# A change to a kernel

A Trainium2 kernel in Tile for eight cores. Each change is traced through the code before it is run; then its result is given, and at the end why.

## The inputs

From the reference program:

~~~python
D_MODEL = 1024
BATCH = 1
SEQ = 512
DEPTH = 1
DEC_BATCH = 1
DEC_SEQ = 2048
PAST_LEN = 128
HEAD_DIM = 64
DIFF_HEADS = D_MODEL // (4 * HEAD_DIM)
DIFF_VDIM = 2 * HEAD_DIM
DIFF_WIDTH = DIFF_HEADS * DIFF_VDIM
SWA_HEADS = D_MODEL // (2 * HEAD_DIM)
SWA_KV_HEADS = SWA_HEADS // 4
SWA_GROUP = SWA_HEADS // SWA_KV_HEADS
SWA_WIDTH = SWA_HEADS * HEAD_DIM
MIX_WIDTH = DIFF_WIDTH + SWA_WIDTH
WINDOW = 128
BLOCK = 128
QBLOCK = 128
N_EXPERTS = 16
EXPERT_FF = 1024
CAPACITY_FACTOR = 2
ROPE_THETA = 10000.0
EPS = 1e-6
W_DQ = DIFF_HEADS * 2 * HEAD_DIM
W_DK = DIFF_HEADS * 2 * HEAD_DIM
W_DV = DIFF_WIDTH
W_SQ = SWA_HEADS * HEAD_DIM
W_SK = SWA_KV_HEADS * HEAD_DIM
W_SV = SWA_KV_HEADS * HEAD_DIM
IN_WIDTH = W_DQ + W_DK + W_DV + W_SQ + W_SK + W_SV
kernel_name = "hymba_diff_band_gqa_expert_choice_encoder"
_drawn_inputs = setup_float32
def setup_float32(seed: int = 0) -> dict:
    key = jax.random.key(0)
    ks = jax.random.split(key, 24)
    f32 = jnp.float32
    nrm = lambda k, shape, s: jax.random.normal(k, shape, f32) * s
    gain = lambda k, shape: 1.0 + 0.05 * jax.random.normal(k, shape, f32)
    return {
        "x_prompt": nrm(ks[0], (BATCH, SEQ, D_MODEL), 1.0),
        "x_sample": nrm(ks[1], (DEC_BATCH, DEC_SEQ, D_MODEL), 1.0),
        "attn_norm": gain(ks[2], (DEPTH, D_MODEL)),
        "w_in": nrm(ks[3], (DEPTH, D_MODEL, IN_WIDTH), D_MODEL ** -0.5),
        "diff_q_norm": gain(ks[4], (DEPTH, HEAD_DIM)),
        "diff_k_norm": gain(ks[5], (DEPTH, HEAD_DIM)),
        "lambda_q1": nrm(ks[6], (DEPTH, HEAD_DIM), 0.1),
        "lambda_k1": nrm(ks[7], (DEPTH, HEAD_DIM), 0.1),
        "lambda_q2": nrm(ks[8], (DEPTH, HEAD_DIM), 0.1),
        "lambda_k2": nrm(ks[9], (DEPTH, HEAD_DIM), 0.1),
        "diff_subln": gain(ks[10], (DEPTH, DIFF_VDIM)),
        "swa_q_norm": gain(ks[11], (DEPTH, HEAD_DIM)),
        "swa_k_norm": gain(ks[12], (DEPTH, HEAD_DIM)),
        "swa_sink": nrm(ks[13], (DEPTH, SWA_HEADS), 0.5),
        "w_out": nrm(ks[14], (DEPTH, MIX_WIDTH, D_MODEL), MIX_WIDTH ** -0.5),
        "ffn_norm": gain(ks[15], (DEPTH, D_MODEL)),
        "w_router": nrm(ks[16], (DEPTH, D_MODEL, N_EXPERTS), D_MODEL ** -0.5),
        "w_gate": nrm(ks[17], (DEPTH, N_EXPERTS, D_MODEL, EXPERT_FF), D_MODEL ** -0.5),
        "w_up": nrm(ks[18], (DEPTH, N_EXPERTS, D_MODEL, EXPERT_FF), D_MODEL ** -0.5),
        "w_down": nrm(ks[19], (DEPTH, N_EXPERTS, EXPERT_FF, D_MODEL), EXPERT_FF ** -0.5),
    }
def setup_float32(seed=0):
    import zlib
    import numpy as np
    out = dict(_drawn_inputs(seed))
    spreads = {}
    factors = {'lambda_q1': 87.24,
     'lambda_k2': 100.924,
     'swa_q_norm': 6.672,
     'swa_k_norm': 8.0,
     'swa_sink': 8.0,
     'lambda_k1': 3.313}
    for name, (base, spread) in spreads.items():
        noise = np.random.default_rng([zlib.crc32(name.encode()), seed]).standard_normal(out[name].shape)
        drawn = base * np.exp(spread * noise) if base else spread * noise
        out[name] = __import__('jax').numpy.asarray(drawn.astype(out[name].dtype))
    for name, factor in factors.items():
        out[name] = (out[name] * factor).astype(out[name].dtype)
    return out
def setup_inputs():
    return {k: jnp.asarray(v).astype(jnp.bfloat16) for k, v in setup_float32(0).items()}
~~~

## The kernel

This version passes the check below. Parts that the changes do not touch are left out, as marked.

~~~python
import math
from contextlib import ExitStack
from itertools import chain
import numpy as np
import ml_dtypes
import concourse.bass as bass
from concourse import mybir
BF = mybir.dt.bfloat16
F32 = mybir.dt.float32
I32 = mybir.dt.int32
F32R = mybir.dt.float32r
ALU = mybir.AluOpType
ACT = mybir.ActivationFunctionType
AX = mybir.AxisListType
AXES = ("core_a", "core_b", "hbm")
NEG = -1.0e30
EPS = 1e-6
SAFE = 40.0 / 8.0
FAR = 20480.0
LAM_INIT = 0.8 - 0.6 * math.exp(0.0)
def input_shard_spec():
    return {
        "x_prompt": (None, AXES, None),
        "x_sample": (None, AXES, None),
        "w_gate": (None, AXES, None, None),
        "w_up": (None, AXES, None, None),
        "w_down": (None, AXES, None, None),
    }
def _tables():
# ... lines 30 to 34 left out
    for m in range(128):
        if m % 64 < 32:
            rot[m + 32, m] = -1.0
        else:
            rot[m - 32, m] = 1.0
    iota = np.broadcast_to(np.arange(128, dtype=f32), (128, 128))
# ... lines 41 to 51 left out
    cc = np.zeros((128, 2, 2, 7), f32)
# ... lines 53 to 64 left out
    t["cg"] = np.concatenate([rst2, drow.reshape(128, 48), qt, lt], 1).astype(f32)
    t["tloc"] = tl.astype(f32).copy()
    inv = 1.0 / (10000.0 ** (np.arange(0, 64, 2, dtype=f32) / 64))
    fr = inv[(p % 64) % 32].astype(f32)
# ... lines 69 to 88 left out
def kernel(tc, ins, outs):
    nc = tc.nc
    V, S, G, T, SY = nc.vector, nc.scalar, nc.gpsimd, nc.tensor, nc.sync
    GROUPS = [list(range(8))]
# ... lines 93 to 96 left out
    def open_pool(stack, name, bufs=1, side="left"):
        return stack.enter_context(tc.sbuf_pool(name=name, bufs=bufs, side=side, reuse_waits="tile"))
    def psA(dt=F32):
        return psum.tile([128, 1024 if dt == F32 else 2048], dt, name="psA", tag="A", bufs=2)
    def psB(dt=F32):
        return psum.tile([128, 512 if dt == F32 else 1024], dt, name="psB", tag="B", bufs=2)
    def psC(dt=F32):
        return psum.tile([128, 512 if dt == F32 else 1024], dt, name="psC", tag="C", bufs=2)
# ... lines 105 to 113 left out
    TT = [128, 128, 64]
    xin = p1.tile([128, 3, 1024], BF, name="xin")
    wo = p1.tile([128, 8, 1024], BF, name="wo")
    mixs = p1.tile([128, 4, 320], BF, name="mixs")
    mixd = p1.tile([128, 8, 160], BF, name="mixd")
    mixp = p1.tile([128, 4, 64], BF, name="mixp")
    def wtile(nm):
        return wpool.tile([128, 8, 1024], BF, name=nm, tag="w", bufs=3)
    big = [wtile("w_in0"), wtile("w_in1"), pj.tile([128, 8, 256], BF, name="w_in2")]
    def wi(k, a, n):
        return big[a // 1024][:, k, a % 1024:a % 1024 + n]
    xs, xp = ins["x_sample"], ins["x_prompt"]
    wiv = ins["w_in"][0].rearrange("(k p) c -> p k c", p=128)
    def const_h(nm):
        a = tabs[nm]
        return nc.inline_tensor(a, name="tb_" + nm), (BF if a.dtype == ml_dtypes.bfloat16 else F32), list(a.shape)
    def cload(nm, eng, pool=const):
        h, dt, shp = const_h(nm)
        tl = pool.tile(shp, dt, name="c_" + nm)
        eng.dma_start(out=tl[:], in_=h[:])
        return tl
    def cload_core(nm, pool=const):
        h, dt, shp = const_h(nm)
        tl = pool.tile(shp[1:], dt, name="c_" + nm)
        SY.dma_start(out=tl[:], in_=h[bass.ds(pid, 1)].rearrange("o p f -> (o p) f"))
        return tl
    grow = const.tile([16, 128], BF, name="grow")
    V.memset(grow[:], 0.0)
    gsub = const.tile([1, 128], BF, name="gsub")
    gnrm = const.tile([4, 64], BF, name="gnrm")
    SY.dma_start(out=xin[:, 0, :], in_=xs[0, 0:128])
    cb0 = cload("cb0", SY)
    ident, blk, rot = cb0[:, 0:128], cb0[:, 128:256], cb0[:, 256:384]
    SY.dma_start(out=xin[:, 1, :], in_=xs[0, 128:256])
    SY.dma_start(out=grow[0:8, :], in_=ins["attn_norm"][0].rearrange("(k p) -> k p", p=128))
    SY.dma_start(out=xin[0:64, 2, :], in_=xp[0])
    SY.dma_start(out=big[1][:, :, 0:512], in_=wiv[:, :, 1024:1536])
    for i, n in enumerate(["swa_k_norm", "swa_q_norm", "diff_k_norm", "diff_q_norm"]):
        SY.dma_start(out=gnrm[i:i + 1, :], in_=ins[n][0:1, :])
    SY.dma_start(out=gsub[:], in_=ins["diff_subln"][0:1, :])
    pid = SY.partition_id()
    cs = cload_core("cs", pj)
    for a, b in ((512, 1024), (0, 512)):
        SY.dma_start(out=big[a // 1024][:, :, a % 1024:a % 1024 + 512], in_=wiv[:, :, a:b])
    SY.dma_start(out=big[2][:], in_=wiv[:, :, 2048:2304])
    SY.dma_start(out=big[1][:, :, 512:1024], in_=wiv[:, :, 1536:2048])
# ... lines 160 to 162 left out
    lv = const.tile([128, 4, 64], BF, name="lv")
    for i, n in enumerate(["lambda_q1", "lambda_k1", "lambda_q2", "lambda_k2"]):
        G.dma_start(out=lv[:, i, :], in_=ins[n][0:1, :].to_broadcast([128, 64]))
    gqk = const.tile([1, 2, 64], BF, name="gqk")
    G.dma_start(out=gqk[:, 0, :], in_=ins["diff_q_norm"][0:1, :])
    G.dma_start(out=gqk[:, 1, :], in_=ins["diff_k_norm"][0:1, :])
    snk = const.tile([128, 12], BF, name="snk")
    G.dma_start(out=snk[:, 0:8], in_=ins["swa_sink"][0:1, :].to_broadcast([128, 8]))
    for x in range(2):
        V.tensor_copy(out=snk[64 * x:64 * x + 64, 8:12], in_=snk[64 * x:64 * x + 64, x:8:2])
    cf = cload("cf", G)
    jj, rst, ccnt = cf[:, 0:7], cf[:, 7:55], cf[:, 55:83]
    wr = const.tile([128, 8, 16], BF, name="wr")
    G.dma_start(out=wr[:], in_=ins["w_router"][0].rearrange("(k p) e -> p k e", p=128))
    fg = const.tile([128, 1024], BF, name="fg")
    G.dma_start(out=fg[:], in_=ins["ffn_norm"][0:1, :].to_broadcast([128, 1024]))
    base = const.tile([128, 1], F32, name="base")
    wov = ins["w_out"][0]
    W = {}
    def load_w(nm, e, tl, after=None):
        if after is not None:
            V.tensor_copy(out=tl[0:1, 0, 0:1], in_=after)
        SY.dma_start(out=tl[:], in_=ins["w_" + nm][0, e].rearrange("(k p) f -> p k f", p=128))
        W[nm, e] = tl
    epsc = const.tile([128, 1], F32, name="epsc")
    V.memset(epsc[:], EPS)
    eps2 = const.tile([128, 1], F32, name="eps2")
    V.memset(eps2[:], EPS * EPS)
    pg_ = psB(BF)
    T.transpose(out=pg_[:, 0:16], in_=grow[:], identity=ident[0:16, 0:16])
    gcol = const.tile([128, 16], F32, name="gcol")
    V.tensor_copy(out=gcol[:, 0:8], in_=pg_[:, 0:8])
    anorm = gcol[:, 0:8]
    def rsqrt(out, in_, scale, tmp):
        S.activation(out=tmp, in_=in_, func=ACT.Ln, scale=scale, bias=epsc[0:in_.shape[0]])
        S.activation(out=out, in_=tmp, func=ACT.Exp, scale=-0.5)
    ssx = pj.tile([128, 3], F32, name="ssx")
    V.memset(ssx[:], 1.0)
    rx = pj.tile([128, 3], F32, name="rx")
    tmpx = pj.tile([128, 3], F32, name="tmpx")
    xT = pj.tile([128, 8, 320], BF, name="xT")
    xL = pj.tile([128, 8, 320], BF, name="xL")
    for t in range(3):
        M = TT[t]
        ps = psB(BF).rearrange("p (k f) -> p k f", k=8)
        for k in range(8):
            T.transpose(out=ps[:, k, 0:M], in_=xin[0:M, t, 128 * k:128 * k + 128], identity=ident[0:M, 0:M])
        tm = wk.tile([128, 8, 128], F32, name="tm", bufs=2)
        V.tensor_tensor(out=tm[:, :, 0:M], in0=ps[:, :, 0:M], in1=anorm.unsqueeze(2).to_broadcast([128, 8, M]), op=ALU.mult)
        S.copy(out=xT[:, :, 128 * t:128 * t + M], in_=tm[:, :, 0:M])
        G.tensor_tensor(out=xL[:, :, 128 * t:128 * t + M], in0=tm[:, :, 0:M], in1=xT[:, :, 128 * t:128 * t + M], op=ALU.subtract)
    for t in range(3):
        M = TT[t]
        sqj = psA()
        S.activation(out=sqj[0:M, :], in_=xin[0:M, t, :], func=ACT.Square, accum_out=ssx[0:M, t:t + 1])
    rsqrt(rx[:], ssx[:], 1.0 / 1024, tmpx[:])
    ee = pj.tile([128, 3], F32, name="ee")
    S.activation(out=ee[:], in_=ssx[:], func=ACT.Identity, scale=EPS / 1024, bias=eps2[:])
    pe_ = psB()
    for t in range(3):
        M = TT[t]
        dg = wk.tile([128, 128], BF, name="dge")
        V.tensor_scalar(out=dg[:], in0=ident, scalar1=ee[:, t:t + 1], scalar2=None, op0=ALU.mult)
        T.matmul(pe_[:, 128 * t:128 * t + M], lhsT=ones, rhs=dg[:, 0:M], start=(t == 0), stop=True, skip_group_check=True)
    erow = pj.tile([128, 320], BF, name="erow")
    S.activation(out=erow[:], in_=pe_[:, 0:320], func=ACT.Copy, scale=1.0 / 128)
    def xcols(ap, t):
        return ap[:, 128 * t:128 * t + TT[t]]
    qs = att.tile([128, 8, 160], BF, name="qs")
    ks = att.tile([128, 8, 320], BF, name="ks")
    vs = att.tile([128, 8, 3, 130], BF, name="vs")
    qr = att.tile([128, 8, 160], BF, name="qr")
    kr = att.tile([128, 8, 320], BF, name="kr")
    vr = att.tile([128, 8, 3, 130], BF, name="vr")
    qp = att.tile([128, 2, 8, 160], BF, name="qp")
    kr1 = att.tile([128, 8, 320], BF, name="kr1")
    sks = att.tile([128, 320], F32, name="sks")
    svs = att.tile([128, 3, 128], BF, name="svs")
    sqp = att.tile([128, 8, 320], F32R, name="sqp")
    skd = nc.dram_tensor("skd", [12, 128, 320], F32)
    svd = nc.dram_tensor("svd", [12, 128, 384], BF)
    zt = pj.tile([128, 384], BF, name="zt")
    zf = pj.tile([128, 320], F32, name="zf")
# ... lines 246 to 255 left out
        G.dma_start(out=skd[r], in_=zf[:])
        G.dma_start(out=svd[r], in_=zt[:])
    def project(n, col, write):
# ... lines 259 to 266 left out
        sq = wk.tile([128, 320], BF, name="sq")
        S.activation(out=sq[:], in_=z[:, 0:320], func=ACT.Square)
        zc = wk.tile([128, 320], dt, name="zc" + n[0])
        zs = wk.tile([128, 320], dt, name="zs" + n[0])
        V.tensor_tensor(out=zc[:], in0=z[:, 0:320], in1=cs[:, 0:320], op=ALU.mult)
        V.tensor_tensor(out=zs[:], in0=z[:, 0:320], in1=cs[:, 320:640], op=ALU.mult)
        ps = psA()
# ... lines 274 to 277 left out
        lnt = wk.tile([128, 320], F32, name="lnt", bufs=1)
        rs = wk.tile([128, 320], F32, name="rs")
        S.activation(out=lnt[:], in_=ps[:, 0:320], func=ACT.Ln)
        S.activation(out=rs[:], in_=lnt[:], func=ACT.Exp, scale=-0.5)
        write(ps[:, 512:832], rs)
    for t in range(3):
        M = TT[t]
        ps = psB()
# ... lines 286 to 288 left out
        S.activation(out=vs[0:M, 0::2, t, 0:128], in_=pv, func=ACT.Copy, scale=rx[0:M, t:t + 1])
        V.tensor_scalar(out=vs[0:M, 1::2, t, 0:128], in0=pv, scalar1=rx[0:M, t:t + 1], scalar2=None, op0=ALU.mult)
    pg2 = psB(BF)
    T.transpose(out=pg2[0:64, 0:4], in_=gnrm[:], identity=ident[0:4, 0:4])
    T.transpose(out=pg2[:, 8:9], in_=gsub[:], identity=ident[0:1, 0:1])
    for x in range(2):
        V.tensor_copy(out=gcol[64 * x:64 * x + 64, 8:12], in_=pg2[0:64, 0:4])
    V.tensor_copy(out=gcol[:, 12:13], in_=pg2[:, 8:9])
    V.tensor_copy(out=base[:], in_=cs[:, 640:641])
    dgm, rgm = {}, {}
    for i, n in enumerate(["sk", "sq", "dk", "dq"]):
        dt = F32R if n[0] == "s" else BF
        d = const.tile([128, 128], dt, name="dg_" + n)
        r = const.tile([128, 128], dt, name="rg_" + n)
        V.tensor_scalar(out=d[:], in0=ident, scalar1=gcol[:, 8 + i:9 + i], scalar2=None, op0=ALU.mult)
        V.tensor_scalar(out=r[:], in0=rot, scalar1=gcol[:, 8 + i:9 + i], scalar2=None, op0=ALU.mult)
        dgm[n], rgm[n] = d, r
    sublng = const.tile([128, 1], F32, name="sublng")
    V.tensor_scalar(out=sublng[:], in0=gcol[:, 12:13], scalar1=1.0 - LAM_INIT, scalar2=None, op0=ALU.mult)
    for h in range(4):
        def wr_k(a, rs, h=h):
            V.tensor_tensor(out=ks[:, 2 * h, :], in0=a, in1=rs[:], op=ALU.mult)
            G.tensor_copy(out=ks[:, 2 * h + 1, :], in_=ks[:, 2 * h, :])
        project("dk", 512 + 128 * h, wr_k)
    for h in range(4):
        def wr_q(a, rs, h=h):
            for lo, hi, o in ((0, 256, 0), (256, 320, 128)):
                V.tensor_tensor(out=qs[:, 2 * h:2 * h + 2, o:o + (hi - lo) // 2],
                                in0=a[:, lo:hi].rearrange("p (x f) -> p x f", x=2),
                                in1=rs[:, lo:hi].rearrange("p (x f) -> p x f", x=2), op=ALU.mult)
        project("dq", 128 * h, wr_q)
    with tc.collective(replica_groups=GROUPS, shared_outs=[kr[:], vr[:], qr[:]], sems=3) as cc:
# ... lines 321 to 324 left out
        cc.remote_dma_broadcast_einops(qr[:], qs[:], remote_sem=s4, rearrange="R p S f -> S p R f")
        cc.wait_inc(s1, 16, acquire=[vr[:]])
        cc.wait_inc(s0, 16, acquire=[kr[:]])
        cc.wait_inc(s4, 16, acquire=[qr[:]])
    for c in range(2):
        V.tensor_copy(out=qp[64 * c:64 * c + 64, c], in_=qr[64 * c:64 * c + 64])
    for i in range(4):
        V.tensor_copy(out=kr1[64:128, 2 * i:2 * i + 2, :], in_=kr[64:128, 2 * i:2 * i + 2, :])
        V.memset(kr[64:65, 2 * i:2 * i + 2, :], 1.0)
    kc = (kr, kr1)
    for t in range(3):
        M = TT[t]
        ps = psB()
        for k in range(8):
            T.matmul(ps[0:M, 0:128], lhsT=xcols(xT[:, k, :], t), rhs=wi(k, 2176, 128), start=(k == 0), stop=(k == 7))
        S.activation(out=svs[0:M, t, :], in_=ps[0:M, 0:128], func=ACT.Copy, scale=rx[0:M, t:t + 1])
    def wr_sk(a, rs):
        V.tensor_tensor(out=sks[:].bitcast(F32R), in0=a, in1=rs[:], op=ALU.mult)
    project("sk", 2048, wr_sk)
    for j in range(4):
        def wr_sq(a, rs, j=j):
            g = j // 2
            for x in range(2):
                pr = slice(64 * x, 64 * x + 64)
                V.tensor_tensor(out=sqp[64 * g:64 * g + 64, 2 * j + x, :], in0=a[pr, :], in1=rs[pr, :], op=ALU.mult)
        project("sq", 1536 + 128 * j, wr_sq)
    with tc.collective(replica_groups=GROUPS, shared_outs=[skd[2:10], svd[2:10]], sems=2) as cc:
        s2, s3 = cc.sems
        cc.remote_dma_broadcast_einops(skd[2:10], sks[:], remote_sem=s2, repeat="R p f -> S R p f")
        cc.remote_dma_broadcast_einops(svd[2:10], svs[:].rearrange("p t f -> p (t f)"), remote_sem=s3, repeat="R p f -> S R p f")
        cc.wait_inc(s2, 16, acquire=[skd[2:10]])
        cc.wait_inc(s3, 16, acquire=[svd[2:10]])
    skw = att.tile([128, 768], F32R, name="skw")
    skp = att.tile([128, 320], F32R, name="skp")
    svw = att.tile([128, 4, 128], BF, name="svw")
    svp = att.tile([64, 5, 128], BF, name="svp")
    SY.dma_start(out=skw[:].bitcast(F32).rearrange("p (r f) -> p r f", r=3), in_=skd[bass.ds(pid + 1, 3), :, 0:256].rearrange("r p f -> p r f"))
    SY.dma_start(out=skp[:].bitcast(F32).rearrange("p (r f) -> p r f", r=5), in_=skd[bass.ds(pid, 5), :, 256:320].rearrange("r p f -> p r f"))
    SY.dma_start(out=svw[:, 0:1, :], in_=svd[bass.ds(pid + 1, 1), :, 128:256].rearrange("r p f -> p r f"))
    SY.dma_start(out=svw[:, 1:3, :], in_=svd[bass.ds(pid + 2, 1), :, 0:256].rearrange("r p (t f) -> p (r t) f", t=2))
    SY.dma_start(out=svw[:, 3:4, :], in_=svd[bass.ds(pid + 3, 1), :, 0:128].rearrange("r p f -> p r f"))
    SY.dma_start(out=svp[:], in_=svd[bass.ds(pid, 5), 0:64, 256:384].rearrange("r p f -> p r f"))
    psec.close()
    w2s = ExitStack()
    w2p = open_pool(w2s, "w2", side="right")
    wks = ExitStack()
    wk = open_pool(wks, "wka", bufs=2)
    lprod = wk.tile([128, 2, 64], F32, name="lprod", bufs=1)
    V.tensor_tensor(out=lprod[:], in0=lv[:, 0::2, :], in1=lv[:, 1::2, :], op=ALU.mult)
    lsum = const.tile([128, 2], F32, name="lsum")
    V.tensor_reduce(out=lsum[:], in_=lprod[:], axis=AX.X, op=ALU.add)
    S.activation(out=lsum[:], in_=lsum[:], func=ACT.Exp)
    nlam = const.tile([128, 1], F32, name="nlam")
    V.tensor_tensor(out=nlam[:], in0=lsum[:, 1:2], in1=lsum[:, 0:1], op=ALU.subtract)
    V.tensor_scalar(out=nlam[:], in0=nlam[:], scalar1=-LAM_INIT, scalar2=None, op0=ALU.add)
    gm = const.tile([1, 4], F32, name="gm")
    V.tensor_reduce(out=gm[:, 0:2], in_=gqk[:], axis=AX.X, op=ALU.max, apply_absolute_value=True)
    V.tensor_tensor(out=gm[:, 2:3], in0=gm[:, 0:1], in1=gm[:, 1:2], op=ALU.mult)
    gf = const.tile([1, 1], I32, name="gf")
    V.tensor_scalar(out=gf[:], in0=gm[:, 2:3], scalar1=SAFE, scalar2=None, op0=ALU.is_gt)
    unsafe = nc.values_load(gf[0:1, 0:1], min_val=0, max_val=1)
    sink = const.tile([128, 12], F32, name="sink")
    V.tensor_copy(out=sink[:], in_=snk[:])
    nsink = const.tile([128, 12], F32, name="nsink")
    V.tensor_scalar(out=nsink[:], in0=sink[:], scalar1=-1.0, scalar2=None, op0=ALU.mult)
    class Soft:
        def __init__(self, nh, so):
            self.P = wk.tile([128, 4, 384], BF, name="P")
            self.st = wk.tile([128, 4, 4], F32, name="st")
            self.nh, self.so = nh, so
        def score(self, i, ps, W):
            st = self.st
            V.tensor_reduce(out=st[:, 0, i:i + 1], in_=ps, axis=AX.X, op=ALU.max, negate=True)
            V.scalar_tensor_tensor(out=st[:, 1, i:i + 1], in0=st[:, 0, i:i + 1], scalar=0.125,
                                   in1=nsink[:, self.so + i:self.so + i + 1], op0=ALU.mult, op1=ALU.min)
            S.activation(out=self.P[:, i, 0:W], in_=ps, func=ACT.Exp, scale=0.125, bias=st[:, 1, i:i + 1], accum_out=st[:, 2, i:i + 1])
        def norm(self, W):
            st, n = self.st, self.nh
            V.tensor_tensor(out=st[:, 3, 0:n], in0=st[:, 1, 0:n], in1=sink[:, self.so:self.so + n], op=ALU.add)
            S.activation(out=st[:, 3, 0:n], in_=st[:, 3, 0:n], func=ACT.Exp)
            V.tensor_tensor(out=st[:, 2, 0:n], in0=st[:, 2, 0:n], in1=st[:, 3, 0:n], op=ALU.add)
            V.reciprocal(out=st[:, 2, 0:n], in_=st[:, 2, 0:n])
            for i in range(n):
                V.tensor_scalar(out=self.P[:, i, 0:W], in0=self.P[:, i, 0:W], scalar1=st[:, 2, i:i + 1], scalar2=None, op0=ALU.mult)
    def band_sample(b, g):
# ... lines 410 to 419 left out
        pts = wk.tile([128, 3, 4, 128], BF, name="pts")
# ... lines 421 to 432 left out
    def band_prompt(g):
        sm = Soft(2, 8 + 2 * g)
        for i in range(2):
            ps = psB()
            T.matmul(ps[:, 0:320], lhsT=ident, rhs=ms[:, 768:1088], start=True, stop=False, skip_group_check=True)
            lq = wk.tile([128, 128], F32R, name="lq")
# ... lines 439 to 443 left out
        pts = wk.tile([128, 3, 4, 128], BF, name="pts")
# ... lines 445 to 456 left out
    dos = att.tile([128, 8, 160], BF, name="dos")
    with tc.If(unsafe > 0):
        nm = wk.tile([128, 2, 10], BF, name="nm", bufs=1)
        for c in range(2):
            for j in range(10):
                mt = wk.tile([128, 2], F32, name="mt")
                lm = wk.tile([128, 128], BF, name="lm")
# ... lines 464 to 478 left out
        for c in range(2):
            pt = psB(BF)
            T.transpose(out=pt[0:10, 0:128], in_=nm[:, c, :], identity=ident)
            nr = wk.tile([16, 128], BF, name="nr")
# ... lines 483 to 495 left out
    for nm, e in (("gate", 1), ("up", 1)):
        load_w(nm, e, w2p.tile([128, 8, 1024], BF, name=nm + str(e), tag="w2", bufs=2), qp[0:1, 0, 0, 0:1])
    def finish(acc, dst):
        rec = wk.tile([128, 4], F32, name="rec")
# ... lines 500 to 503 left out
        rec2 = wk.tile([128, 2], F32, name="rec2")
        V.tensor_scalar(out=rec2[:], in0=rec[:, 1:4:2], scalar1=nlam[:], scalar2=None, op0=ALU.mult)
        o = wk.tile([128, 2, 128], F32, name="o")
        o2 = wk.tile([128, 2, 128], F32, name="o2")
# ... lines 508 to 510 left out
        o3 = wk.tile([128, 2, 128], F32, name="o3")
        G.tensor_tensor(out=o3[:], in0=o[:], in1=o[:], op=ALU.mult)
        ss = wk.tile([128, 2], F32, name="ss")
        V.tensor_reduce(out=ss[:], in_=o3[:], axis=AX.X, op=ALU.add)
        rr = wk.tile([128, 2], F32, name="rr")
        rsqrt(rr[:], ss[:], 1.0 / 128, ss[:])
        ob = wk.tile([128, 2, 128], BF, name="ob")
# ... lines 518 to 522 left out
    def diff_sample(qc):
        acc = [psC() for _ in range(2)]
        for k2 in range(8):
# ... lines 526 to 530 left out
            P = wk.tile([128, 2, 2, 256], BF, name="Pd", bufs=3)
# ... lines 532 to 539 left out
            yield
        def dst(pt):
            V.tensor_scalar(out=dos[:, 2 * qc:2 * qc + 2, 0:128], in0=pt[:, 0:2, :], scalar1=sublng[:], scalar2=None, op0=ALU.mult)
        finish(acc, dst)
    def diff_prompt():
        acc = [psC() for _ in range(2)]
        for r2 in range(4):
# ... lines 547 to 550 left out
            P = wk.tile([128, 2, 2, 256], BF, name="Pd", bufs=3)
# ... lines 552 to 559 left out
            yield
        def dst(pt):
            for q in range(2):
                V.tensor_scalar(out=dos[:, 4 * q:4 * q + 4, 128:160], in0=pt[:, q, :].rearrange("p (r f) -> p r f", r=4),
                                scalar1=sublng[:], scalar2=None, op0=ALU.mult)
# ... lines 565 to 572 left out
    with tc.collective(replica_groups=GROUPS, shared_outs=[mixd[:]], sems=1) as cc:
        cc.remote_dma_broadcast_einops(mixd[:], dos[:], remote_sem=cc.sems[0], rearrange="R p S f -> S p R f")
        cc.wait_inc(cc.sems[0], 16, acquire=[mixd[:]])
    wks.close()
    asec.close()
    rs1 = ExitStack()
    r1 = open_pool(rs1, "r1", side="right")
    x2 = r1.tile([128, 3, 1024], F32, name="x2")
    hb = r1.tile([128, 3, 1028], BF, name="hb")
    affs = r1.tile([128, 3, 16], F32, name="affs")
    affr = r1.tile([128, 8, 3, 2], F32, name="affr")
    hd = nc.dram_tensor("hd", [8, 320, 1028], BF)
# ... lines 585 to 589 left out
    for t in range(3):
        M = TT[t]
        ps = psA()
        for kk in (4, 5, 6, 7, 0, 1, 2, 3):
            if kk < 4:
                l = mixd[:, 2 * kk + t, 0:128] if t < 2 else mixp[:, kk, :]
            else:
                l = xcols(mixs[:, kk - 4, :], t)
            for n in range(2):
                T.matmul(ps[0:M, 512 * n:512 * n + 512], lhsT=l, rhs=wo[:, kk, 512 * n:512 * n + 512], start=(kk == 4), stop=(kk == 3))
        V.tensor_tensor(out=x2[0:M, t, :], in0=ps[0:M, :], in1=xin[0:M, t, :], op=ALU.add)
        sj = wk2.tile([128, 1024], BF, name="sj")
        st = wk2.tile([128, 4], F32, name="st2")
        S.activation(out=sj[0:M, :], in_=x2[0:M, t, :], func=ACT.Square, accum_out=st[0:M, 0:1])
        rsqrt(st[0:M, 2:3], st[0:M, 0:1], 1.0 / 1024, st[0:M, 1:2])
        V.scalar_tensor_tensor(out=hb[0:M, t, 0:1024], in0=x2[0:M, t, :], scalar=st[0:M, 2:3], in1=fg[0:M, :], op0=ALU.mult, op1=ALU.mult)
        pt = psB(BF).rearrange("p (k f) -> p k f", k=8)
        for k in range(8):
            T.transpose(out=pt[:, k, 0:M], in_=hb[0:M, t, 128 * k:128 * k + 128], identity=ident[0:M, 0:M])
        hT = wk2.tile([128, 8, 128], BF, name="hT")
        S.copy(out=hT[:, :, 0:M], in_=pt[:, :, 0:M])
        pl = psC()
        for k in range(8):
            T.matmul(pl[0:M, 0:16], lhsT=hT[:, k, 0:M], rhs=wr[:, k, :], start=(k == 0), stop=(k == 7))
        sl = wk2.tile([128, 4], F32, name="sl")
        V.tensor_reduce(out=sl[0:M, 0:1], in_=pl[0:M, 0:16], axis=AX.X, op=ALU.max, negate=True)
        ej = wk2.tile([128, 16], F32, name="ej")
        S.activation(out=ej[0:M, :], in_=pl[0:M, 0:16], func=ACT.Exp, bias=sl[0:M, 0:1], accum_out=sl[0:M, 1:2])
        S.activation(out=sl[0:M, 2:3], in_=sl[0:M, 1:2], func=ACT.Ln)
        V.tensor_scalar(out=affs[0:M, t, :], in0=pl[0:M, 0:16], scalar1=sl[0:M, 0:1], scalar2=sl[0:M, 2:3], op0=ALU.add, op1=ALU.subtract)
    with tc.collective(replica_groups=GROUPS, shared_outs=[affr[:]], sems=1) as cc:
        cc.remote_dma_broadcast_einops(affr[:], affs[:], remote_sem=cc.sems[0], rearrange="R p t (S e) -> S p R t e", sizes={"e": 2})
        cc.wait_inc(cc.sems[0], 16, acquire=[affr[:]])
    V.tensor_copy(out=hb[:, :, 1024:1026], in_=affr[:, 0:3, 0, :])
    with tc.collective(replica_groups=GROUPS, shared_outs=[hd[:]], sems=1) as cc:
        for t in range(3):
            M = TT[t]
            cc.remote_dma_broadcast_einops(hd[:, 128 * t:128 * t + M, :], hb[0:M, t, :], remote_sem=cc.sems[0], repeat="R p f -> S R p f")
        cc.wait_inc(cc.sems[0], 48, acquire=[hd[:]])
    wk2s.close()
    p1s.close()
    fs = ExitStack()
    main = open_pool(fs, "main")
    wk2 = open_pool(fs, "wk3", bufs=2)
    VV = main.tile([128, 2, 24], F32, name="VV")
    for e in range(2):
        V.tensor_copy(out=VV[:, e, 0:16].rearrange("p (r t) -> p r t", t=2), in_=affr[:, :, 0:2, e])
        V.tensor_copy(out=VV[:, e, 16:24], in_=affr[:, :, 2, e])
    th = main.tile([128, 2, 2], F32, name="th")
    V.memset(th[:], -128.0)
    cand = main.tile([128, 4, 7], F32, name="cand")
    cv = cand[:].rearrange("p (e s) j -> p e s j", e=2)
    cmp = main.tile([128, 2, 7, 24], BF, name="cmp")
    cnt = main.tile([128, 2, 2, 7], F32, name="cnt")
    kk_ = main.tile([128, 2, 2], F32, name="kk_")
    thv = th[:].rearrange("p e s -> p (e s)")
    SEQ = ((0, 16), (16, 24))
    for rd in range(7):
# ... lines 648 to 650 left out
        for s, (a, b) in enumerate(SEQ):
            V.tensor_tensor(out=cmp[:, :, :, a:b], in0=VV[:, :, a:b].unsqueeze(2).to_broadcast([128, 2, 7, b - a]),
                            in1=cv[:, :, s, :].unsqueeze(3).to_broadcast([128, 2, 7, b - a]), op=ALU.is_ge)
        pc = psB()
        T.matmul(pc[:, 0:336], lhsT=ones, rhs=cmp[:].rearrange("p a b c -> p (a b c)"), start=True, stop=True)
        pcv = pc[:, 0:336].rearrange("p (e j c) -> p e j c", e=2, j=7)
# ... lines 657 to 661 left out
    mask = main.tile([128, 2, 24], F32, name="mask")
# ... lines 663 to 665 left out
    mb = main.tile([128, 48], BF, name="mb")
    V.tensor_copy(out=mb[:], in_=mf)
    pc = psB()
    T.matmul(pc[:, 0:48], lhsT=ones, rhs=mb[:], start=True, stop=True)
    T.matmul(pc[:, 64:112], lhsT=upper, rhs=mb[:], start=True, stop=True)
    inc = main.tile([128, 48], F32, name="inc")
# ... lines 672 to 674 left out
    pos = main.tile([128, 2, 24], F32, name="pos")
    V.scalar_tensor_tensor(out=pos[:].rearrange("p e c -> p (e c)"), in0=inc[:], scalar=1.0, in1=mf, op0=ALU.add, op1=ALU.mult)
    V.tensor_scalar(out=pos[:], in0=pos[:], scalar1=-1.0, scalar2=None, op0=ALU.add)
    lo1 = main.tile([128, 2, 16], F32, name="lo1")
    V.tensor_scalar(out=lo1[:], in0=pos[:, :, 0:16], scalar1=128.0, scalar2=None, op0=ALU.is_ge)
    V.scalar_tensor_tensor(out=pos[:, :, 0:16], in0=lo1[:], scalar=-128.0, in1=pos[:, :, 0:16], op0=ALU.mult, op1=ALU.add)
    pay = main.tile([128, 2, 24, 3], F32, name="pay")
    for i in range(2):
        V.tensor_copy(out=pay[:, :, :, i], in_=gidt[:, 24 * i:24 * i + 24].unsqueeze(1).to_broadcast([128, 2, 24]))
    S.activation(out=pay[:, :, :, 2], in_=VV[:], func=ACT.Exp)
    pay2 = main.tile([128, 2, 16, 2, 3], BF, name="pay2")
    payp = main.tile([128, 2, 8, 3], BF, name="payp")
# ... lines 687 to 690 left out
    scol = main.tile([128, 2, 3, 2], F32, name="scol")
    V.memset(scol[:], 0.0)
    gidi = main.tile([128, 2, 3], I32, name="gidi")
    xe = [main.tile([128, 8, 320], BF, name="xe%d" % e) for e in range(2)]
    hdf = hd[:].rearrange("r t d -> (r t) d")
    for e in range(2):
        pq = psC()
        for c in range(16):
            oh = wk2.tile([128, 128], BF, name="oh", bufs=6)
            V.tensor_scalar(out=oh[:], in0=iota, scalar1=pos[:, e, c:c + 1], scalar2=None, op0=ALU.is_equal)
            T.matmul(pq[:, 0:6], lhsT=oh[:], rhs=pay2[:, e, c].rearrange("p u f -> p (u f)"), start=(c == 0), stop=(c == 15))
        pq2 = psC()
        for c in range(8):
            oh = wk2.tile([128, 128], BF, name="oh", bufs=6)
            V.tensor_scalar(out=oh[:, 0:64], in0=iota[:, 0:64], scalar1=pos[:, e, 16 + c:17 + c], scalar2=None, op0=ALU.is_equal)
            T.matmul(pq2[0:64, 0:3], lhsT=oh[:, 0:64], rhs=payp[:, e, c, :], start=(c == 0), stop=(c == 7))
        raw = wk2.tile([128, 3, 3], F32, name="raw")
        V.tensor_copy(out=raw[:, 0:2, :], in_=pq[:, 0:6].rearrange("p (u f) -> p u f", u=2))
        V.tensor_copy(out=raw[0:64, 2, :], in_=pq2[0:64, 0:3])
        for (p_, u0, u1) in ((128, 0, 2), (64, 2, 3)):
            V.tensor_tensor(out=scol[0:p_, e, u0:u1, 0], in0=raw[0:p_, u0:u1, 0], in1=raw[0:p_, u0:u1, 1], op=ALU.add)
            V.tensor_copy(out=scol[0:p_, e, u0:u1, 1], in_=raw[0:p_, u0:u1, 2])
        emp = wk2.tile([128, 3], F32, name="emp")
        V.tensor_scalar(out=emp[:], in0=scol[:, e, :, 0], scalar1=0.0, scalar2=FAR, op0=ALU.is_equal, op1=ALU.mult)
        V.scalar_tensor_tensor(out=scol[:, e, :, 0], in0=scol[:, e, :, 0], scalar=-64.0, in1=emp[:], op0=ALU.add, op1=ALU.add)
        V.tensor_scalar(out=gidi[:, e, :], in0=scol[:, e, :, 0], scalar1=2559.0, scalar2=None, op0=ALU.min)
        for u, n in enumerate((128, 128, 64)):
            xg = wk2.tile([128, 1028], BF, name="xg", bufs=4)
            G.indirect_dma_start(out=xg[0:n, :], out_offset=None, in_=hdf,
                                 in_offset=bass.IndirectOffsetOnAxis(ap=gidi[0:n, e, u:u + 1], axis=0))
            pt = psB(BF).rearrange("p (k f) -> p k f", k=8)
            for k in range(8):
                T.transpose(out=pt[:, k, 0:n], in_=xg[0:n, 128 * k:128 * k + 128], identity=ident[0:n, 0:n])
            (V.tensor_copy if u % 2 == 0 else S.copy)(out=xe[e][:, :, 128 * u:128 * u + n], in_=pt[:, :, 0:n])
    load_w("down", 1, wtile("down1"))
    idr = main.tile([128, 8, 6], F32, name="idr")
    ids = main.tile([128, 6], F32, name="ids")
    V.tensor_copy(out=ids[:], in_=scol[:, :, :, 0].rearrange("p e t -> p (e t)"))
    with tc.collective(replica_groups=GROUPS, shared_outs=[idr[:]], sems=1) as cc:
        cc.remote_dma_broadcast_einops(idr[:], ids[:], remote_sem=cc.sems[0], repeat="R p f -> S p R f")
        cc.wait_inc(cc.sems[0], 16, acquire=[idr[:]])
    cg = cload("cg", S, main)
    rst2, drow, qt, lt = cg[:, 0:48], cg[:, 48:96], cg[:, 96:100], cg[:, 100:104]
    tloc = cload("tloc", S, main)
    idl = main.tile([128, 2, 8, 3], F32, name="idl")
    V.tensor_scalar(out=idl[:], in0=idr[:].rearrange("p r (e u) -> p e r u", e=2), scalar1=base[:], scalar2=None, op0=ALU.subtract)
    lts = main.tile([128, 2, 5, 16], BF, name="lts")
    V.memset(lts[:], 0.0)
    for e in range(2):
        for i, tau in enumerate((0.0, 128.0, 256.0)):
            V.tensor_scalar(out=lts[:, e, i, :].rearrange("p (r u) -> p r u", u=2), in0=idl[:, e, :, 0:2], scalar1=tau, scalar2=None, op0=ALU.is_lt)
        for i, tau in enumerate((256.0, 320.0)):
            V.tensor_scalar(out=lts[:, e, 3 + i, 0:16:2], in0=idl[:, e, :, 2], scalar1=tau, scalar2=None, op0=ALU.is_lt)
    pc2 = psB()
    T.matmul(pc2[:, 0:160], lhsT=ones, rhs=lts[:].rearrange("p e i c -> p (e i c)"), start=True, stop=True)
    cl = main.tile([128, 2, 5, 8], F32, name="cl")
    V.tensor_reduce(out=cl[:], in_=pc2[:, 0:160].rearrange("p (e i r u) -> p e i r u", e=2, i=5, u=2), axis=AX.X, op=ALU.add)
    ln_ = main.tile([128, 2, 3, 8], F32, name="ln_")
    st_ = main.tile([128, 2, 3, 8], F32, name="st_")
# ... lines 750 to 753 left out
    li = main.tile([128, 2, 3, 8], F32, name="li")
    lnf, lif, stf = [x[:].rearrange("p e t r -> p (e t r)") for x in (ln_, li, st_)]
    V.tensor_tensor_scan(out=lif, data0=rst2, data1=lnf, initial=0.0, op0=ALU.mult, op1=ALU.add)
    lp = main.tile([128, 2, 3, 8], F32, name="lp")
# ... lines 758 to 761 left out
    ls = main.tile([128, 2, 3, 8], F32, name="ls")
    V.tensor_copy(out=ls[:, :, :, 0:1], in_=st_[:, :, :, 0:1])
    V.tensor_tensor(out=ls[:, :, :, 1:8], in0=st_[:, :, :, 1:8], in1=st_[:, :, :, 0:7], op=ALU.subtract)
    over = main.tile([1, 4], F32, name="over")
    overi = main.tile([1, 1], I32, name="overi")
# ... lines 767 to 771 left out
    lpt = main.tile([128, 2, 4, 8], F32, name="lpt")
    lst = main.tile([128, 2, 4, 8], F32, name="lst")
    tot = main.tile([128, 2, 4], F32, name="tot")
    for dst_, src_ in ((lpt, lp), (lst, ls), (tot, li)):
        f = (lambda x, sl, t: x[sl, :, t]) if dst_ is not tot else (lambda x, sl, t: x[sl, :, t, 7])
        g_ = (lambda x, sl, t: x[sl, :, t])
        for sl, k, t in ((slice(0, 128), 0, 0), (slice(0, 128), 1, 1), (slice(0, 64), 2, 0), (slice(64, 128), 2, 1), (slice(0, 128), 3, 2)):
            V.tensor_copy(out=g_(dst_, sl, k), in_=f(src_, sl, t))
    boff = main.tile([128, 4], F32, name="boff")
    V.tensor_scalar(out=boff[:], in0=lt, scalar1=base[:], scalar2=None, op0=ALU.add)
    def list_rows(pool, q, lp_, ls_, tot_, shape):
        a = pool.tile([128] + shape + [8], F32, name="lra")
        V.tensor_tensor(out=a[:], in0=q.unsqueeze(len(shape) + 1).to_broadcast([128] + shape + [8]), in1=lp_, op=ALU.is_ge)
        V.tensor_tensor(out=a[:], in0=a[:], in1=ls_, op=ALU.mult)
        rw = pool.tile([128] + shape, F32, name="lrw")
        V.tensor_reduce(out=rw[:], in_=a[:], axis=AX.X, op=ALU.add)
        V.tensor_tensor(out=rw[:], in0=rw[:], in1=q, op=ALU.add)
        ri = pool.tile([128] + shape, I32, name="lri")
        V.tensor_scalar(out=ri[:], in0=rw[:], scalar1=2559.0, scalar2=None, op0=ALU.min)
        pen = pool.tile([128] + shape, F32, name="lpen")
# ... lines 792 to 794 left out
    qb = main.tile([128, 2, 4], F32, name="qb")
# ... lines 796 to 798 left out
    pb = main.tile([128, 2, 4], F32, name="pb")
    for e in range(2):
        V.tensor_tensor(out=pb[:, e, :], in0=lpen[:, e, :], in1=boff[:], op=ALU.subtract)
    def pick(pool, e, ri, off):
        xg = pool.tile([128, RW], BF, name="yg", bufs=4)
        G.indirect_dma_start(out=xg[:], out_offset=None, in_=yd[e][:].rearrange("r t d -> (r t) d"),
                             in_offset=bass.IndirectOffsetOnAxis(ap=ri, axis=0))
        ix = pool.tile([128, 1], F32, name="yix", bufs=4)
        V.scalar_tensor_tensor(out=ix[:], in0=xg[:, 1024:1025], scalar=off, in1=xg[:, 1025:1026], op0=ALU.add, op1=ALU.add)
        oc = pool.tile([128, 128], BF, name="yoc", bufs=4)
        V.tensor_scalar(out=oc[:], in0=tloc[:], scalar1=ix[:], scalar2=None, op0=ALU.is_equal)
        return xg, oc
    def spread(ps, M, parts):
        for i, (xg, oc, sl) in enumerate(parts):
            for n in range(2):
                T.matmul(ps[0:M, 512 * n:512 * n + 512], lhsT=oc[sl, 0:M], rhs=xg[sl, 512 * n:512 * n + 512],
                         start=(i == 0), stop=(i == len(parts) - 1))
    ALL, LO, HI = slice(0, 128), slice(0, 64), slice(64, 128)
    RW = 1028
    yd = [nc.dram_tensor("yd%d" % e, [8, 320, RW], BF) for e in range(2)]
    SLOT = (128, 128, 64)
    yo = main.tile([128, 3, 1024], BF, name="yo")
    def combine(e, t, put):
        ps = psA()
        if t == 2:
            parts = [pick(main, e, lri[:, e, 3:4], pb[:, e, 3:4]) + (ALL,)]
        else:
            if (e, "tail") not in tails:
                tails[e, "tail"] = pick(main, e, lri[:, e, 2:3], pb[:, e, 2:3])
            parts = [pick(main, e, lri[:, e, t:t + 1], pb[:, e, t:t + 1]) + (ALL,), tails[e, "tail"] + ((LO, HI)[t],)]
        spread(ps, TT[t], parts)
        put(ps)
    tails = {}
    for e in range(2):
        hh = main.tile([128, 8, 320], BF, name="hh", tag="hh", bufs=2)
        for f in range(8):
            pg = psB()
            pu = psC()
            for k in range(8):
                T.matmul(pg[:, 0:320], lhsT=W["gate", e][:, k, 128 * f:128 * f + 128], rhs=xe[e][:, k, :], start=(k == 0), stop=(k == 7))
            for k in range(8):
                T.matmul(pu[:, 0:320], lhsT=W["up", e][:, k, 128 * f:128 * f + 128], rhs=xe[e][:, k, :], start=(k == 0), stop=(k == 7))
            sg = wk2.tile([128, 320], BF, name="sg")
            S.activation(out=sg[:], in_=pg[:, 0:320], func=ACT.Silu)
            V.tensor_tensor(out=hh[:, f, :], in0=pu[:, 0:320], in1=sg[:], op=ALU.mult)
        ye = main.tile([128, 3, RW], BF, name="ye", tag="ye", bufs=2)
        idc = wk2.tile([128, 3, 2], F32, name="idc")
        idi = wk2.tile([128, 3, 2], I32, name="idi")
        V.tensor_copy(out=idi[:, :, 0], in_=scol[:, e, :, 0])
        V.tensor_scalar(out=idi[:, :, 1], in0=idi[:, :, 0], scalar1=63, scalar2=None, op0=ALU.bitwise_and)
        V.tensor_copy(out=idc[:], in_=idi[:])
        V.tensor_copy(out=ye[:, :, 1025], in_=idc[:, :, 1])
        V.tensor_tensor(out=ye[:, :, 1024], in0=idc[:, :, 0], in1=idc[:, :, 1], op=ALU.subtract)
        V.memset(ye[:, :, 1026:RW], 0.0)
        for u in (2, 0, 1):
            M = SLOT[u]
            ps = psA()
            for f in range(8):
                for n in range(2):
                    T.matmul(ps[0:M, 512 * n:512 * n + 512], lhsT=hh[:, f, 128 * u:128 * u + M], rhs=W["down", e][:, f, 512 * n:512 * n + 512],
                             start=(f == 0), stop=(f == 7))
            V.tensor_scalar(out=ye[0:M, u, 0:1024], in0=ps[0:M, :], scalar1=scol[0:M, e, u, 1:2], scalar2=None, op0=ALU.mult)
        with tc.collective(replica_groups=GROUPS, shared_outs=[yd[e][:]], sems=1) as cc:
            for u in (2, 0, 1):
                n = SLOT[u]
                cc.remote_dma_broadcast_einops(yd[e][:, 128 * u:128 * u + n, :], ye[0:n, u, :], remote_sem=cc.sems[0], repeat="R p f -> S R p f")
            cc.wait_inc(cc.sems[0], 48, acquire=[yd[e][:]])
        if e == 0:
            for t in (2, 0, 1):
                def put(ps, t=t):
                    V.tensor_tensor(out=x2[0:TT[t], t, :], in0=ps[0:TT[t], :], in1=x2[0:TT[t], t, :], op=ALU.add)
                combine(0, t, put)
    toolong = nc.values_load(overi[0:1, 0:1], min_val=0, max_val=1)
    with tc.If(toolong > 0):
        for e in range(2):
            for t in range(3):
                for k in range(7 if t < 2 else 3):
                    q1 = wk2.tile([128, 1], F32, name="q1")
                    V.tensor_scalar(out=q1[:], in0=qt[:, 0:1], scalar1=float((192 if t < 2 else 128) + 128 * k), scalar2=None, op0=ALU.add)
                    ri, pen = list_rows(wk2, q1[:], lp[:, e, t:t + 1, :], ls[:, e, t:t + 1, :], li[:, e, t, 7:8], [1])
                    kt = t if t < 2 else 3
                    V.tensor_tensor(out=pen[:], in0=pen[:], in1=boff[:, kt:kt + 1], op=ALU.subtract)
                    xg, oc = pick(wk2, e, ri[:], pen[:])
                    ps = psA()
                    spread(ps, TT[t], [(xg, oc, ALL)])
                    V.tensor_tensor(out=x2[0:TT[t], t, :], in0=ps[0:TT[t], :], in1=x2[0:TT[t], t, :], op=ALU.add)
    fin = [wtile("fin0"), w2p.tile([128, 8, 1024], BF, name="fin1", tag="w2", bufs=2), wtile("fin2")]
    osv = outs[1][0].rearrange("(r t p) d -> t p r d", r=8, t=2)
    for t in (2, 0, 1):
        M = TT[t]
        def put(ps, t=t, M=M):
            V.tensor_tensor(out=yo[0:M, t, :], in0=ps[0:M, :], in1=x2[0:M, t, :], op=ALU.add)
        combine(1, t, put)
        with tc.collective(replica_groups=GROUPS, shared_outs=[fin[t][0:M]], sems=1) as cc:
            cc.remote_dma_broadcast_einops(fin[t][0:M], yo[0:M, t, :], remote_sem=cc.sems[0], repeat="R p f -> S p R f")
            cc.wait_inc(cc.sems[0], 16, acquire=[fin[t][0:M]])
        SY.dma_start(out=osv[t] if t < 2 else outs[0][0].rearrange("(r p) d -> p r d", r=8), in_=fin[t][0:M])
# ... lines 896 to 900 left out
~~~

## The check

Each version is built for the chip and then run in the instruction-level simulator with its race detector on. The run must end, and the outputs must be finite and agree with the reference within bounds. A version can fail by a data race, a semaphore race, a deadlock, NaN or inf, wrong values, a read of memory that it has not written, or a refusal by the build. The simulator fills memory that was never written with NaN and refuses most reads of bytes that still belong to an earlier tile. Tile gives a tile its slot at its first write; tiles of one tag take their slots in the order in which the code first writes them, while other ready work may be reordered; a deadlock over slots is found when the kernel is built.

## Change 1, to the kernel above

~~~diff
--- before.py
+++ after.py
@@ -5,6 +5,8 @@
 import ml_dtypes
 import concourse.bass as bass
 from concourse import mybir
+from concourse.libnrt import PhysicalAddress, get_dma_mask_from_physical
+from concourse.replica_groups import logical_to_physical_core_id
 BF = mybir.dt.bfloat16
 F32 = mybir.dt.float32
 I32 = mybir.dt.int32
@@ -692,6 +694,7 @@
     V.memset(scol[:], 0.0)
     gidi = main.tile([128, 2, 3], I32, name="gidi")
     xe = [main.tile([128, 8, 320], BF, name="xe%d" % e) for e in range(2)]
+    XO = (0, 192, 128)
     hdf = hd[:].rearrange("r t d -> (r t) d")
     for e in range(2):
         pq = psC()
@@ -721,7 +724,7 @@
             pt = psB(BF).rearrange("p (k f) -> p k f", k=8)
             for k in range(8):
                 T.transpose(out=pt[:, k, 0:n], in_=xg[0:n, 128 * k:128 * k + 128], identity=ident[0:n, 0:n])
-            (V.tensor_copy if u % 2 == 0 else S.copy)(out=xe[e][:, :, 128 * u:128 * u + n], in_=pt[:, :, 0:n])
+            (V.tensor_copy if u % 2 == 0 else S.copy)(out=xe[e][:, :, XO[u]:XO[u] + n], in_=pt[:, :, 0:n])
     load_w("down", 1, wtile("down1"))
     idr = main.tile([128, 8, 6], F32, name="idr")
     ids = main.tile([128, 6], F32, name="ids")
@@ -831,16 +834,6 @@
     tails = {}
     for e in range(2):
         hh = main.tile([128, 8, 320], BF, name="hh", tag="hh", bufs=2)
-        for f in range(8):
-            pg = psB()
-            pu = psC()
-            for k in range(8):
-                T.matmul(pg[:, 0:320], lhsT=W["gate", e][:, k, 128 * f:128 * f + 128], rhs=xe[e][:, k, :], start=(k == 0), stop=(k == 7))
-            for k in range(8):
-                T.matmul(pu[:, 0:320], lhsT=W["up", e][:, k, 128 * f:128 * f + 128], rhs=xe[e][:, k, :], start=(k == 0), stop=(k == 7))
-            sg = wk2.tile([128, 320], BF, name="sg")
-            S.activation(out=sg[:], in_=pg[:, 0:320], func=ACT.Silu)
-            V.tensor_tensor(out=hh[:, f, :], in0=pu[:, 0:320], in1=sg[:], op=ALU.mult)
         ye = main.tile([128, 3, RW], BF, name="ye", tag="ye", bufs=2)
         idc = wk2.tile([128, 3, 2], F32, name="idc")
         idi = wk2.tile([128, 3, 2], I32, name="idi")
@@ -850,19 +843,45 @@
         V.tensor_copy(out=ye[:, :, 1025], in_=idc[:, :, 1])
         V.tensor_tensor(out=ye[:, :, 1024], in0=idc[:, :, 0], in1=idc[:, :, 1], op=ALU.subtract)
         V.memset(ye[:, :, 1026:RW], 0.0)
-        for u in (2, 0, 1):
+        we = wk2
+        def up(c0, c1):
+            for f in range(8):
+                pg = psB()
+                pu = psC()
+                for k in range(8):
+                    T.matmul(pg[:, c0:c1], lhsT=W["gate", e][:, k, 128 * f:128 * f + 128], rhs=xe[e][:, k, c0:c1], start=(k == 0), stop=(k == 7))
+                for k in range(8):
+                    T.matmul(pu[:, c0:c1], lhsT=W["up", e][:, k, 128 * f:128 * f + 128], rhs=xe[e][:, k, c0:c1], start=(k == 0), stop=(k == 7))
+                sg = we.tile([128, 320], BF, name="sg")
+                S.activation(out=sg[:, c0:c1], in_=pg[:, c0:c1], func=ACT.Silu)
+                V.tensor_tensor(out=hh[:, f, c0:c1], in0=pu[:, c0:c1], in1=sg[:, c0:c1], op=ALU.mult)
+        def down(u, halves):
             M = SLOT[u]
             ps = psA()
-            for f in range(8):
-                for n in range(2):
-                    T.matmul(ps[0:M, 512 * n:512 * n + 512], lhsT=hh[:, f, 128 * u:128 * u + M], rhs=W["down", e][:, f, 512 * n:512 * n + 512],
-                             start=(f == 0), stop=(f == 7))
-            V.tensor_scalar(out=ye[0:M, u, 0:1024], in0=ps[0:M, :], scalar1=scol[0:M, e, u, 1:2], scalar2=None, op0=ALU.mult)
+            for h in range(halves):
+                lo, hi = h * 1024 // halves, (h + 1) * 1024 // halves
+                for f in range(8):
+                    for n in range(lo, hi, 512):
+                        T.matmul(ps[0:M, n:n + 512], lhsT=hh[:, f, XO[u]:XO[u] + M], rhs=W["down", e][:, f, n:n + 512],
+                                 start=(f == 0), stop=(f == 7))
+                V.tensor_scalar(out=ye[0:M, u, lo:hi], in0=ps[0:M, lo:hi], scalar1=scol[0:M, e, u, 1:2], scalar2=None, op0=ALU.mult)
+        if e == 0:
+            up(0, 320)
+            down(2, 1)
+            down(0, 1)
+            down(1, 1)
+        else:
+            up(0, 192)
+            down(0, 1)
+            down(2, 1)
+            up(192, 320)
+            down(1, 2)
         with tc.collective(replica_groups=GROUPS, shared_outs=[yd[e][:]], sems=1) as cc:
-            for u in (2, 0, 1):
+            sends = [(2, 0, RW), (0, 0, RW), (1, 0, RW)] if e == 0 else [(0, 0, RW), (2, 0, RW), (1, 0, 512), (1, 512, RW)]
+            for u, lo, hi in sends:
                 n = SLOT[u]
-                cc.remote_dma_broadcast_einops(yd[e][:, 128 * u:128 * u + n, :], ye[0:n, u, :], remote_sem=cc.sems[0], repeat="R p f -> S R p f")
-            cc.wait_inc(cc.sems[0], 48, acquire=[yd[e][:]])
+                cc.remote_dma_broadcast_einops(yd[e][:, 128 * u:128 * u + n, lo:hi], ye[0:n, u, lo:hi], remote_sem=cc.sems[0], repeat="R p f -> S R p f")
+            cc.wait_inc(cc.sems[0], 16 * len(sends), acquire=[yd[e][:]])
         if e == 0:
             for t in (2, 0, 1):
                 def put(ps, t=t):
@@ -882,17 +901,31 @@
                     ps = psA()
                     spread(ps, TT[t], [(xg, oc, ALL)])
                     V.tensor_tensor(out=x2[0:TT[t], t, :], in0=ps[0:TT[t], :], in1=x2[0:TT[t], t, :], op=ALU.add)
-    fin = [wtile("fin0"), w2p.tile([128, 8, 1024], BF, name="fin1", tag="w2", bufs=2), wtile("fin2")]
+    fin = [wtile("fin0"), main.tile([128, 8, 1024], BF, name="fin1"), wtile("fin2")]
+    for t in range(3):
+        G.memset(fin[t][0:TT[t]].bitcast(F32), 0.0)
     osv = outs[1][0].rearrange("(r t p) d -> t p r d", r=8, t=2)
-    for t in (2, 0, 1):
-        M = TT[t]
-        def put(ps, t=t, M=M):
-            V.tensor_tensor(out=yo[0:M, t, :], in0=ps[0:M, :], in1=x2[0:M, t, :], op=ALU.add)
-        combine(1, t, put)
-        with tc.collective(replica_groups=GROUPS, shared_outs=[fin[t][0:M]], sems=1) as cc:
-            cc.remote_dma_broadcast_einops(fin[t][0:M], yo[0:M, t, :], remote_sem=cc.sems[0], repeat="R p f -> S p R f")
-            cc.wait_inc(cc.sems[0], 16, acquire=[fin[t][0:M]])
-        SY.dma_start(out=osv[t] if t < 2 else outs[0][0].rearrange("(r p) d -> p r d", r=8), in_=fin[t][0:M])
+    with tc.collective(replica_groups=GROUPS, shared_outs=[fin[t][0:TT[t]] for t in range(3)], sems=3) as cc:
+        for t in (2, 0, 1):
+            M = TT[t]
+            def put(ps, t=t, M=M):
+                V.tensor_tensor(out=yo[0:M, t, :], in0=ps[0:M, :], in1=x2[0:M, t, :], op=ALU.add)
+            combine(1, t, put)
+            orow = osv[t] if t < 2 else outs[0][0].rearrange("(r p) d -> p r d", r=8)
+            for arm in tc.SwitchCoreId([mybir.EngineType.Pool]):
+                rank = arm.logical % 8
+                phys = [logical_to_physical_core_id(arm.logical - rank + r, arm.node_id_4) for r in range(8)]
+                masks = [get_dma_mask_from_physical(x, phys[0]) for x in phys]
+                if rank == 0:
+                    if t == 2:
+                        cc.wait_entry_barrier(synchronizes=[fin[x][0:TT[x]] for x in range(3)])
+                    cc.wait_inc(cc.sems[t], sum(bin(m).count("1") for m in masks[1:]), acquire=[fin[t][0:M]])
+                else:
+                    first = PhysicalAddress.from_phys(phys[0], node_id=arm.node_id_4)
+                    cc.remote_dma(fin[t][0:M, rank, :], yo[0:M, t, :], remote_sem=cc.sems[t], pid=first.pnc, routing_id=first.rid,
+                                  dma_engine_mask=masks[rank])
+            SY.dma_start(out=orow[:, 0], in_=yo[0:M, t, :])
+            SY.dma_start(out=orow[:, 1:8], in_=fin[t][0:M, 1:8])
     rs1.close()
     w2s.close()
     fs.close()
~~~

### Trace

1. Hunks in order.
 - Imports: `PhysicalAddress`, `get_dma_mask_from_physical`, `logical_to_physical_core_id`.
 - `XO = (0, 192, 128)`: column starts for slots u=0,1,2 in `xe[e]`, used by the gather's copies.
 - The gate/up loop moves below the `ye` id columns and becomes `up(c0, c1)` (tags psB, psC, `sg`); the down loop becomes `down(u, halves)` (psA, two banks).
 - Sends of `yd[e]`: three for e=0, four for e=1, with wait `16 * len(sends)`.
 - `fin1` moves from tag "w2" to pool `main`; three `G.memset` on `fin`.
 - The three final collectives become one with three semaphores; ranks 1..7 send only to rank 0, and two output DMAs run per t.

2. Do the `xe` columns tile the 320? u=0 writes 0:128, u=2 writes 128:192 (n=64), u=1 writes 192:320. They are disjoint and complete. `down` reads `hh[:, f, XO[u]:XO[u] + M]` with `SLOT` 128, 128, 64: the same ranges. `scol[0:M, e, u, 1:2]` and `ye[0:M, u, ...]` stay indexed by u, so the permutation is internal.

3. Is `hh` written before each read? For e=0, `up(0, 320)` writes everything, then down 2, 0, 1. For e=1, `up(0, 192)` covers u=0 (0:128) and u=2 (128:192). `down(1, 2)` comes after `up(192, 320)`, which covers 192:320. In `up`, `sg` is written and read on the same c0:c1, so its unwritten part is never read. The closures see the current `e`, `hh` and `ye`, since each is called inside its own iteration.

4. PSUM in `up`: `pg[:, c0:c1]` with c1 at most 320 F32 lies in one 2 KiB bank. Each of gate and up has its own tag, `start` at k=0 and `stop` at k=7, so no two groups are open in one bank. A columns-only start clears the whole bank's bits, but no older partial sum there is still being accumulated.

5. PSUM in `down`. With halves=1, `range(0, 1024, 512)` gives n=0, 512: two groups interleaved, in two different banks. With halves=2, h=0 gives n=0 only and VectorE then reads columns 0:512; h=1 gives n=512. Can TensorE write while VectorE reads? Yes, but the write goes to the second bank. The Trainium skill's PSUM page says different banks run clean. `W["down", e][:, f, n:n + 512]` ends at 1024 at most.

6. Sends for e=1: (0,0:1028), (2,0:1028), (1,0:512), (1,512:1028). Rows of `yd` are 0:128, 256:320, and 128:256 twice with complementary columns. The id columns 1024, 1025 and the zeros 1026:1028 travel with the last piece. Four sends at 16 give 64, and the wait is 64; e=0 has three and 48. All sent bytes of `ye` are written: 0:1024 by `down`, the rest by the id lines for all partitions. `pick` reads whole rows only after that wait.

7. Does moving the id block earlier change anything? `idc`, `idi` and the `ye` columns depend only on `scol`, complete before the loop. `ye` has tag bufs 2 for two tiles, so e=1 waits on nothing.

8. Space: `fin1` adds 16384 bytes to `main`. Visible sizes: tag "w" 49152, "w2" 32768, r1 18848, `main` about 72000 (xe 10240, hh 10240, ye 12352, yo 6144, yg about 8300, fin1 16384, the rest small), wk3 about 21300 (two gather tags of about 8300), const about 9400. This is roughly 203500 against about 212992 usable (208 KiB on the Trainium skill's SBUF page). Some pieces of const and main are left out, so the margin of about 9 KiB is an estimate; it does not show a refusal.

9. Slots of "w" for `fin0` and `fin2`: after `down1` they take slots freed by older weights. The loads of expert 0 are left out, but with three slots and `down1` taking one, the other two belong to tiles whose readers are e=0 matmuls. `G.memset` is now the first write and waits for those releases. Nothing in e=0 depends on the memset, so no cycle forms. `fin1` has its own slot.

10. Legality of `G.memset(fin[t][0:TT[t]].bitcast(F32), 0.0)`: SBUF, GPSIMD, 8192 BF as 4096 F32 per partition, aligned to 4. It covers exactly the partitions that the output DMA reads (128, 128, 64). So on ranks 1..7 `fin[t][0:M, 1:8]` is zero, not NaN.

11. Can a rank's write reach rank 0's `fin` before rank 0's memset? On rank 0 the t=2 arm runs `wait_entry_barrier(synchronizes=[fin...])` for all three tiles, and the collective lists all three in `shared_outs`. Ranks 1..7 issue `cc.remote_dma` inside the same collective without an explicit barrier call, as the broadcast calls elsewhere do. Whether `remote_dma` waits by itself is builder behaviour, not printed; rank 0, which sends nothing, is the one arm that needs the explicit call, which fits that reading.

12. Semaphore counts. Rank 0 waits on `sems[t]` for the sum of bit counts of `masks[1:]`; rank r sends with `dma_engine_mask=masks[r]`. Each rank computes the same `masks` list from the same `phys`. One increment per engine in the mask makes the total the exact full count of seven sends, so no partial landing can satisfy it. Each t has its own semaphore, so t=0 sends cannot fill t=2's wait.

13. Deadlock on the Pool queue? On rank 0, the t=2 wait precedes the Pool gathers for t=0 and t=1. It needs ranks 1..7 to send t=2, which needs `yd[1]`, already complete on those ranks through the earlier collective. Rank r's t=2 send does not depend on anything rank 0 does later. The wait ends. In `combine`, t=2 uses one `yg`, then tail, t=0, t=1: four buffers, with e=0's four earlier uses released.

14. Output DMAs. `orow` is p r d, so `orow[:, 0]` takes `yo[0:M, t, :]` and `orow[:, 1:8]` takes seven slots. On rank 0 this is its own rows at r=0, then each rank r's rows at `fin[t][0:M, rank, :]`: complete and in order. `fin`'s slot 0 is never needed. The read of `fin` follows the acquiring wait. The two output regions are disjoint.

15. On ranks 1..7 the outputs hold their own rows at r=0 and zeros elsewhere: finite but not the answer. Does the check compare those cores? The text says only "the outputs". If each core's copy were compared this would be wrong values; if the first core's copy is the output, rank 0's is full. The code gives only rank 0 the whole result and zero-fills the others, consistent with a single gathered copy.

16. Weighing. The arithmetic, columns, banks, counts and slots close. Remaining doubts are the output copies of ranks 1..7 (wrong values), the entry ordering of `remote_dma` (a race), and space. The riskiest new access is the remote write into rank 0's `fin`, closed, if `cc.remote_dma` waits for entry by itself, by `shared_outs` together with the exact mask-count wait. The forecast is a pass.

Verdict before the run: it passes the check (chance of passing: 74 in 100).

### Result

The version passed the check.

## Why change 1 passed

A near version read memory that it had not written, or went out of bounds:

~~~text
concourse.bass_interp.WorkerFailure: Worker process crashed during simulation: 2 (exit code 1), 3 (exit code 1), 4 (exit code 1), 5 (exit code 1), 8 (exit code 1)
Worker 2 raised RuntimeError: Attempt to read data for sbuf tensor fin2_4320 (id: 728) accessed memory that's potentially conflicting with
- down0_1080 (line 123, id: 188)
(The other workers' errors are in this exception's `raised`, and on stderr.)
~~~

From that version to this one:

~~~diff
--- before.py
+++ after.py
@@ -902,5 +902,7 @@
                     spread(ps, TT[t], [(xg, oc, ALL)])
                     V.tensor_tensor(out=x2[0:TT[t], t, :], in0=ps[0:TT[t], :], in1=x2[0:TT[t], t, :], op=ALU.add)
-    fin = [wtile("fin0"), w2p.tile([128, 8, 1024], BF, name="fin1", tag="w2", bufs=2), wtile("fin2")]
+    fin = [wtile("fin0"), main.tile([128, 8, 1024], BF, name="fin1"), wtile("fin2")]
+    for t in range(3):
+        G.memset(fin[t][0:TT[t]].bitcast(F32), 0.0)
     osv = outs[1][0].rearrange("(r t p) d -> t p r d", r=8, t=2)
     with tc.collective(replica_groups=GROUPS, shared_outs=[fin[t][0:TT[t]] for t in range(3)], sems=3) as cc:
~~~

The place most likely to break was the final gather into `fin`. In the change, only rank 0 receives; the other ranks send with `cc.remote_dma`, and the gather writes no slot of their own `fin`, yet every core runs `SY.dma_start(out=orow[:, 1:8], in_=fin[t][0:M, 1:8])`. Tile gives a tile its slot at its first write, and `fin0` and `fin2` share tag "w" with the weights.

The lines that keep this right are `for t in range(3):` with `G.memset(fin[t][0:TT[t]].bitcast(F32), 0.0)`. They make a local write on every core, covering exactly the partitions that the DMA reads, after the old slot is released.

The near version lacked them. Its message says reading `fin2` touched memory "potentially conflicting with" `down0`: a tag-"w" weight tile. It names worker 2 in full and lists 3, 4, 5 and 8 as crashed too, which fits ranks without incoming data, though how workers map to ranks is not printed. The same step moved `fin1` from tag "w2" into `main`; the message does not concern that tile.

On rank 0 the read follows `cc.wait_inc` with `acquire=[fin[t][0:M]]`: such a wait holds this core's later accesses to the acquired buffer.

The trace in hindsight. The forecast was right. Step 10 decided it, though it named NaN; the near version was refused over the earlier tile `down0`, which step 9's slot reuse foreshadows.

Step 13 is false: "the t=2 wait precedes the Pool gathers": here `cc.wait_inc` on `cc.sems[t]`, without `block_collective`, executes nothing and holds no engine. Later accesses to `fin[t][0:M]` wait, but this wait does not stall the Pool queue. Step 16 misplaced the risk: the fault in the near version was the read of `fin` on a core, not the remote write into rank 0's `fin`.

Step 8's sum was an estimate with left-out pieces; the build settles space. Step 9 leaned on left-out loads; the message confirms a `down0` tile in the slot. Steps 11 and 15 guessed at entry ordering and at which copies are compared; the pass settles both for this checker, and nothing about the chip. Step 12's one increment per mask bit rests on builder behaviour not printed; the run agrees.

To carry over. When a gather is narrowed to one receiving core, check that every other core still running the read has written that tile locally first, especially where the tile takes a reused tag slot.
